# A change to a kernel

A Trainium2 kernel in Tile. Each change is traced through the code before it is run; then its result is given, and at the end why.

## The inputs

From the reference program:

~~~python
D_MODEL = 1024
BATCH = 1
SEQ = 512
DEPTH = 1
CHUNK = 64
EPS = 1e-6
D_A = D_MODEL
CONV_A = 3
D_B = D_MODEL
LRU_HEADS = 16
LRU_BW = D_B // LRU_HEADS
CONV_B = 4
LRU_C = 8.0
D_C = D_MODEL
RWKV_HEAD = 64
RWKV_HEADS = D_C // RWKV_HEAD
R_W = 64
R_A = 64
R_V = 32
R_G = 128
LNX_EPS = RWKV_HEAD * 1e-5
D_FF = 4 * D_MODEL
N_BRANCH = 3
COLS_A = 3 * D_A
COLS_B = 2 * D_B
COLS_GATE = N_BRANCH * D_MODEL
COLS_C = 3 * D_C + R_W + R_A + R_G
N_IN = COLS_A + COLS_B + COLS_GATE + COLS_C
kernel_name = "hybrid_conv_rglru_rwkv7_block"
_drawn_inputs = setup_inputs
def setup_inputs(seed: int = 0) -> dict:
    key = jax.random.key(seed)
    ks = iter(jax.random.split(key, 48))
    L = DEPTH
    def nrm(shape, scale):
        return jax.random.normal(next(ks), shape, jnp.float32) * scale
    def uni(shape, lo, hi):
        return jax.random.uniform(next(ks), shape, jnp.float32, lo, hi)
    rad = uni((L, D_B), 0.9, 0.999)
    lru_a_param = jnp.log(jnp.expm1(-jnp.log(rad)))
    LV = max(L - 1, 0)
    return {
        "x": nrm((BATCH, SEQ, D_MODEL), 1.0),
        "norm1_g": 1.0 + nrm((L, D_MODEL), 0.05),
        "w_in": nrm((L, D_MODEL, N_IN), D_MODEL ** -0.5),
        "merge_b": nrm((L, COLS_GATE), 0.01),
        "conv_a_w": nrm((L, CONV_A, D_A), CONV_A ** -0.5),
        "lru_conv_w": nrm((L, CONV_B, D_B), CONV_B ** -0.5),
        "lru_conv_b": nrm((L, D_B), 0.01),
        "lru_wa": nrm((L, LRU_HEADS, LRU_BW, LRU_BW), LRU_BW ** -0.5),
        "lru_ba": nrm((L, D_B), 0.01),
        "lru_wi": nrm((L, LRU_HEADS, LRU_BW, LRU_BW), LRU_BW ** -0.5),
        "lru_bi": nrm((L, D_B), 0.01),
        "lru_a_param": lru_a_param,
        "rwkv_mu": uni((L, COLS_C), 0.0, 1.0),
        "rwkv_w0": uni((L, D_C), -6.0, 1.0),
        "rwkv_w2": nrm((L, R_W, D_C), 0.1 * R_W ** -0.5),
        "rwkv_a0": nrm((L, D_C), 0.1),
        "rwkv_a2": nrm((L, R_A, D_C), 0.1 * R_A ** -0.5),
        "rwkv_g2": nrm((L, R_G, D_C), R_G ** -0.5),
        "rwkv_kk": 0.85 + nrm((L, D_C), 0.05),
        "rwkv_ka": 1.0 + nrm((L, D_C), 0.05),
        "rwkv_rk": nrm((L, RWKV_HEADS, RWKV_HEAD), 0.1),
        "rwkv_lnx_g": 1.0 + nrm((L, D_C), 0.05),
        "rwkv_lnx_b": nrm((L, D_C), 0.01),
        "rwkv_v0": 1.0 + nrm((LV, D_C), 0.1),
        "rwkv_v1": nrm((LV, D_MODEL, R_V), D_MODEL ** -0.5),
        "rwkv_v2": nrm((LV, R_V, D_C), 0.1 * R_V ** -0.5),
        "w_out": nrm((L, D_MODEL, D_MODEL), D_MODEL ** -0.5),
        "norm2_g": 1.0 + nrm((L, D_MODEL), 0.05),
        "mlp_w1": nrm((L, D_MODEL, D_FF), D_MODEL ** -0.5),
        "mlp_w2": nrm((L, D_FF, D_MODEL), D_FF ** -0.5),
        "final_g": 1.0 + nrm((D_MODEL,), 0.05),
    }
def setup_inputs(seed=0):
    import zlib
    import numpy as np
    out = dict(_drawn_inputs(seed))
    spreads = {}
    factors = {'merge_b': 8.0,
     'lru_conv_b': 8.0,
     'lru_ba': 173.692,
     'lru_bi': 64.0,
     'rwkv_w2': 8.0,
     'rwkv_a0': 5.036,
     'rwkv_a2': 5.255,
     'rwkv_kk': 4.772,
     'rwkv_ka': 4.207,
     'rwkv_lnx_g': 4.028,
     'rwkv_lnx_b': 29.548}
    for name, (base, spread) in spreads.items():
        noise = np.random.default_rng([zlib.crc32(name.encode()), seed]).standard_normal(out[name].shape)
        drawn = base * np.exp(spread * noise) if base else spread * noise
        out[name] = __import__('jax').numpy.asarray(drawn.astype(out[name].dtype))
    for name, factor in factors.items():
        out[name] = (out[name] * factor).astype(out[name].dtype)
    return out
~~~

## The kernel

This version passes the check below. Parts that the changes do not touch are left out, as marked.

~~~python
from contextlib import ExitStack
import numpy as np
import concourse.bass as bass
import concourse.tile as tile
from concourse import mybir
from concourse._compat import with_exitstack
F32 = mybir.dt.float32
F32R = mybir.dt.float32r
I32 = mybir.dt.int32
AF = mybir.ActivationFunctionType
ALU = mybir.AluOpType
AX = mybir.AxisListType.X
PSUM = bass.MemoryType.PSUM
DRAM = bass.MemoryType.DRAM
P = 128
OFF, OFFS, OFFP = 160, 20, 30
CP, CPV, CPI, CPC, CPN = 150, 20, 0, 20, 5
HOT = 6000
N_LA, N_TT, NINV, NG_T, N_LOAD = 8, 1, 24, 4, 6
N_KRV = 22
FILL = {1: (4, 13, 5), 2: (36, 13, 5), 3: (4, 13, 5)}
R0, R1, R2, R3 = 0.85, 0.8, 0.85, 1.6
NWARM = 2
NL, AHEAD = 3, 4
NPAIR, NPS = 16, 8
S = 512
AL, ALM = 256, 2048
D = 1024
KT = 8
NG = 4
NC = 8
L = 64
FF = 4096
NF = FF // P
EPS = 1e-6
LNX_EPS = 64e-5
CW = 0.6065306597126334
GELU_C = 1.5957691216057308
RSQ = 1597463007.0
PAR_N = ["mu_k", "mu_r", "kk", "ka", "rk", "w0", "a0"]
PAR_Q = ["ba", "bi", "mga", "mgb", "mgc", "mu_v", "ca0", "ca1", "ca2", "lc0", "lc1", "lc2", "lc3",
         "lcb", "ap", "lg", "lb"]
PAR = PAR_N + PAR_Q + ["n1", "n2"]
PI = {n: i for i, n in enumerate(PAR)}
HEADS = tuple((x, h) for x in range(8) for h in (1, 0))
def perm_q(q):
    g, h = q // 2, q % 2
    return np.concatenate([np.arange(64) + 64 * (4 * g + 2 * jj + h) for jj in range(2)])
PERM = np.concatenate([perm_q(q) for q in range(8)])
C_B, C_C, C_X, C_XB, C_GB, C_GA = 0, 1024, 2048, 3072, 4096, 5120
C_R, C_K, C_V, C_LR = 8192, 9216, 10240, 11264
def chunk_plan():
    cols, names = [], {}
    def add(name, c):
        names[name] = len(cols)
        cols.append(c)
# ... lines 57 to 71 left out
COLS, CN = chunk_plan()
@with_exitstack
def block_kernel(ctx, tc, xt, win, par, mulr, sw, wout, w1, w2, fg, cst, eyes, out):
    nc = tc.nc
    v, ac, gp, pe, sy = nc.vector, nc.scalar, nc.gpsimd, nc.tensor, nc.sync
    def tt(o, a, b, op):
        return v.tensor_tensor(out=o, in0=a, in1=b, op=op)
    def stt(o, a, s, b, op0, op1):
        return v.scalar_tensor_tensor(out=o, in0=a, scalar=s, in1=b, op0=op0, op1=op1)
    def ts2(o, a, s1, s2, op0, op1):
        return v.tensor_scalar(out=o, in0=a, scalar1=s1, scalar2=s2, op0=op0, op1=op1)
    MUL, ADD, SUB, MAX = ALU.mult, ALU.add, ALU.subtract, ALU.max
    def f(t):
        return t.bitcast(F32)
    cp = ctx.enter_context(tc.tile_pool(name="cp", bufs=1))
    wp = ctx.enter_context(tc.tile_pool(name="wp", bufs=2))
    dp = ctx.enter_context(tc.tile_pool(name="dp", bufs=1, space=DRAM))
    ident = cp.tile([P, P], F32, name="ident")
    bd = cp.tile([P, P], F32R, name="bd")
    mask = cp.tile([P, P], F32, name="mask")
    part = cp.tile([P, len(PAR), KT], F32, name="part")
    mul = cp.tile([P, 2], F32, name="mul")
    epst = cp.tile([P, 1], F32, name="epst")
    x2d = dp.tile([4, P, D], F32, name="x2d")
    pv = lambda n, j: part[:, PI[n], j:j + 1]
    def load_w(src):
        with tc.high_priority(offset=OFF):
            w = new_w()
            sy.dma_start(w[0], src)
            split_w(w, slice(0, D))
            return w
    def new_w():
        return (wp.tile([P, D], F32, tag="raw", name="raw", bufs=2),
                wp.tile([P, D], F32R, tag="whi", name="whi", bufs=3, align_bytes=AL),
                wp.tile([P, D], F32R, tag="wlo", name="wlo", bufs=3, align_bytes=AL))
    def split_w(w, sl):
        raw, hi, lo = w
        ac.copy(hi[:, sl], raw[:, sl])
        tt(lo[:, sl], raw[:, sl], f(hi[:, sl]), SUB)
    def load_half(w, src, i):
        sl = slice(i * S, (i + 1) * S)
        sy.dma_start(w[0][:, sl], src[:, sl])
        split_w(w, sl)
    def wslice(w, kt):
        sl = slice(kt * P, (kt + 1) * P)
        return w[1][:, sl], w[2][:, sl]
    def split(pool, src, tag, rows=slice(0, P), bufs=None):
        th, tl = tag if type(tag) is tuple else (tag + "h", tag + "l")
        hi = pool.tile([P, S], F32R, tag=th, name=th, bufs=bufs)
        lo = pool.tile([P, S], F32R, tag=tl, name=tl, bufs=bufs)
        ac.copy(hi[rows], src)
        tt(lo[rows], src, f(hi[rows]), SUB)
        return hi, lo
    def mm3(ps, wh, wl, xh, xl, start=True, stop=True):
        pe.matmul(ps, wh, xh, start=start, stop=False)
        pe.matmul(ps, wh, xl, start=False, stop=False)
        pe.matmul(ps, wl, xh, start=False, stop=stop)
    def pin(n, mm):
        if not n:
            mm()
            return
        with tc.high_priority(offset=HOT):
            m = mm()
        if m is not None:
            tc.keep_in_program_order(m)
    def rsqrt(x, y, t):
        ts2(y.bitcast(I32), x.bitcast(I32), -0.5, RSQ, MUL, ADD)
        for _ in range(3):
            tt(t, x, y, MUL)
            stt(t, t, -0.5, y, MUL, MUL)
            stt(y, t, 1.5, y, ADD, MUL)
    def rsqrt_rows(pool, o, ps, low, scale=1.0):
        w = pool.tile([P, S], F32, tag="rqw", name="rqw")
        q = pool.tile([P, 3, 16], F32, tag="rqq", name="rqq")
        v.transpose(w, ps)
        wv = w.rearrange("p (b j) -> p b j", j=32)[:, :, 0]
        if scale == 1.0:
            v.tensor_scalar(out=q[:, 0], in0=wv, scalar1=low, scalar2=None, op0=MAX)
        else:
            ts2(q[:, 0], wv, scale, low, MUL, ADD)
        rsqrt(q[:, 0], q[:, 1], q[:, 2])
        v.transpose(o, q[:, 1].unsqueeze(2).to_broadcast([P, 16, 32]))
    ht_ctx = ExitStack()
    htp = ht_ctx.enter_context(tc.tile_pool(name="htp", bufs=1, side="right"))
    hh = htp.tile([P, KT, S], F32R, name="hh", align_bytes=AL)
    hl = htp.tile([P, KT, S], F32R, name="hl", align_bytes=AL)
    ps = ExitStack()
    pp = ps.enter_context(tc.tile_pool(name="pp", bufs=3, space=PSUM))
    pm = ps.enter_context(tc.tile_pool(name="pm", bufs=2, space=PSUM))
    pc = ps.enter_context(tc.tile_pool(name="pc", bufs=1, space=PSUM))
    pro_ctx = ExitStack()
    pro = pro_ctx.enter_context(tc.tile_pool(name="pro", bufs=1, side="right"))
    gr_ctx = ExitStack()
    sp = gr_ctx.enter_context(tc.tile_pool(name="sp", bufs=1))
    HT = S // 2
    def bv_tile(q, dt=F32):
        return sp.tile([P, S], dt, tag=f"bv{q}", name="bv" if dt == F32 else "ml", align_bytes=AL)
    BV = [None] * KT
    lgh, lgl = (sp.tile([P, S], F32R, name=n) for n in ("lgh", "lgl"))
    dv = sp.tile([P, 7, KT], F32, name="dv")
    PL = sp.tile([P, NG, 2, NC], F32, name="PL")
    p1_ctx = ExitStack()
    p1 = p1_ctx.enter_context(tc.tile_pool(name="p1", bufs=1))
    xT = p1.tile([P, KT, S], F32, tag="AXt", name="xT")
    xgh_ = [p1.tile([P, 4, S], F32R, tag=t, name="xgh") for t in ("BKT", "Z")]
    xgh = lambda kt: xgh_[kt // 4][:, kt % 4]
    xgl = pro.tile([P, KT, S], F32R, name="xgl", align_bytes=AL)
    rsb = pro.tile([P, S], F32, name="rsb")
    ones = pro.tile([P, P], F32, name="ones")
    zer = p1.tile([P, S], F32, tag="dg", name="zer")
    gp.memset(zer, 0.0)
    gp.memset(ones, 1.0)
    n1t = pro.tile([P, KT], F32, name="n1t")
# ... lines 185 to 187 left out
    for a, n in ((0, 1), (1, 1), (2, 2)):
        sy.dma_start(xT[:, a:a + n], xt[a:a + n].rearrange("k p t -> p k t"))
    load_half(wlr[0], win[CN[("lr", 0)]], 1)
    for a, n in ((4, 2), (6, 2)):
        sy.dma_start(xT[:, a:a + n], xt[a:a + n].rearrange("k p t -> p k t"))
    wlr.append(new_w())
    for i in range(2):
        load_half(wlr[1], win[CN[("lr", 1)]], i)
    gp.memset(epst[:, 0:1], EPS)
    one = cp.tile([P, 1], F32, name="one")
    gp.memset(one, 1.0)
    wu = pc.tile([P, S], F32, tag="pu", name="wu")
    for i in range(NWARM):
        pe.matmul(wu, ones, zer, start=True, stop=True)
    pst = pm.tile([P, S], F32, tag="pm", name="pst")
    warm = pro.tile([P, 1], F32, name="warm")
    ac.activation(warm, epst[:, 0:1], AF.Tanh)
    t_lr0 = pp.tile([P, S], F32, tag="pp", name="pp")
    sqp_ctx = ExitStack()
    sqp = sqp_ctx.enter_context(tc.tile_pool(name="sqp", bufs=1))
    for kt in range(KT):
        sq = (p1 if kt % 2 else sqp).tile([P, S], F32, tag=f"v{kt // 2 % 2}" if kt % 2 else f"sq{kt // 2}", name="sq")
        ac.activation(xgh(kt), xT[:, kt], AF.Copy, scale=n1t[:, kt:kt + 1])
        stt(xgl[:, kt], xT[:, kt], n1t[:, kt:kt + 1], f(xgh(kt)), MUL, SUB)
        with tc.high_priority(offset=OFFP):
            ac.activation(sq, xT[:, kt], AF.Square)
            if kt % 2 == 1:
                tt(sq, sq, sq_, ADD)
# ... lines 216 to 218 left out
    with tc.high_priority(offset=OFFP):
        rsqrt_rows(pro, rsb, pst, EPS, 1.0 / D)
    c0 = pro.tile([P, P], F32, name="c0")
    sy.dma_start(part, par)
    sy.dma_start(mul, mulr)
    sy.dma_start(c0, cst[:, P:2 * P])
    sy.dma_start(ident, cst[:, 0:P])
    sy.dma_start(mask, cst[:, 2 * P:3 * P])
    def pro_scale():
        for kt in range(KT):
            tt(xT[:, kt], xT[:, kt], rsb, MUL)
            ac.activation(hh[:, kt], xT[:, kt], AF.Copy, scale=n1t[:, kt:kt + 1])
            stt(hl[:, kt], xT[:, kt], n1t[:, kt:kt + 1], f(hh[:, kt]), MUL, SUB)
        ac.copy(bd, c0)
    def proj_raw(w, t):
        for kt in range(KT):
            mm3(t, *wslice(w, kt), xgh(kt), xgl[:, kt], start=kt == 0, stop=kt == KT - 1)
    mpd = dp.tile([KT, P, S], F32, name="mpd")
    axd = dp.tile([NC, P, NG, 2, 4, L], F32, name="axd")
    bkd = dp.tile([NC, P, NG, 2, P], F32, name="bkd")
    rtd = dp.tile([NC, P, NG, 2, L], F32, name="rtd")
    ttd = dp.tile([L, NG, NC * 4, L], F32, name="ttd")
    vtd = dp.tile([NC, L, NG, 4, L], F32, name="vtd")
    lad = [dp.tile([P, 32, 32], F32, name=f"lad{p_}") for p_ in range(2)]
    odd = [dp.tile([L, 32, 32], F32, name=f"odd{p_}") for p_ in range(2)]
    smk = p1.tile([P, S], F32, name="smk")
    gp.memset(smk, 1.0)
    gp.memset(smk.rearrange("p (c t) -> p c t", c=NC)[:, :, 0:1], 0.0)
    def proj(name):
        w = load_w(win[CN[name]])
        t = pp.tile([P, S], F32, tag="pp", name="pp")
        for kt in range(KT):
            wh, wl = wslice(w, kt)
            mm3(t, wh, wl, hh[:, kt], hl[:, kt], start=kt == 0, stop=kt == KT - 1)
            if kt % 2 == 1 and kt < KT - 1:
                yield
        return t
    def drain(gen):
        for _ in gen:
            pass
    def shift(pt, mu, omu, o):
        ac.activation(o, pt, AF.Copy, scale=omu)
        stt(o[:, 1:], pt[:, 0:S - 1], mu, o[:, 1:], MUL, ADD)
    sqp_ctx.close()
    pk_ctx = ExitStack()
    pk = pk_ctx.enter_context(tc.tile_pool(name="pk", bufs=1))
    def W(tag, bufs=1):
        return wk.tile([P, S], F32, tag=tag, name=tag, bufs=bufs)
    def WP(tag, bufs=1):
        return pk.tile([P, S], F32, tag=tag, name=tag, bufs=bufs)
    def unscaled(t, tag):
        o = pro.tile([P, S], F32, tag=tag, name=tag)
        tt(o, t, rsb, MUL)
        return o
    t_lr1 = pp.tile([P, S], F32, tag="pp", name="pp")
    proj_raw(wlr[1], t_lr1)
    omul = p1.tile([P, 2], F32, name="omul")
# ... lines 276 to 286 left out
    t_k0 = pp.tile([P, S], F32, tag="pp", name="pp")
    proj_raw(load_w(win[CN[("k", 0)]]), t_k0)
    t_r0 = pc.tile([P, S], F32, tag="pS", name="r0")
    proj_raw(load_w(win[CN[("r", 0)]]), t_r0)
    ac.activation(lr[0:64], lr[0:64], AF.Tanh)
    lws = p1.tile([P, S], F32R, name="lws")
    las = p1.tile([P, S], F32R, name="las")
# ... lines 294 to 297 left out
    with tc.high_priority(offset=OFFS):
        pro_scale()
    lg = WP("rs")
    shift(unscaled(t_lr1, "us1"), mul[:, 1:2], omul[:, 1:2], lg)
    ac.activation(lg, lg, AF.Tanh, scale=0.5)
    ts2(lg, lg, 0.5, 0.5, MUL, ADD)
    ac.copy(lgh, lg)
# ... lines 305 to 311 left out
    t0, t1, t2 = (p1.tile([P, KT], F32, name=f"spt{i}") for i in range(3))
# ... lines 313 to 315 left out
    v.tensor_scalar(out=t1, in0=t0, scalar1=2.0, scalar2=None, op0=ADD)
    v.reciprocal(t1, t1)
    tt(t0, t0, t1, MUL)
    tt(t1, t0, t0, MUL)
    v.tensor_scalar(out=t2, in0=t1, scalar1=1.0 / 19.0, scalar2=None, op0=MUL)
    for n in range(17, 1, -2):
        stt(t2, t2, 1.0 / n, t1, ADD, MUL)
    stt(t2, t2, 1.0, t0, ADD, MUL)
    v.tensor_scalar(out=t1, in0=apv, scalar1=0.0, scalar2=None, op0=MAX)
    stt(t2, t2, 2.0, t1, MUL, ADD)
    v.tensor_scalar(out=dv[:, N4], in0=t2, scalar1=-4.0, scalar2=None, op0=MUL)
    v.tensor_scalar(out=dv[:, P4], in0=t2, scalar1=4.0, scalar2=None, op0=MUL)
    def load_sw(pool, tag, j, a, n):
        raw = wp.tile([P, 2, P], F32, tag="swr", name="swr", bufs=2)
        sy.dma_start(raw[:, 0:n], sw[j, :, a:a + n])
        hi = pool.tile([P, n, P], F32R, tag=tag + "h", name=tag + "h", bufs=1)
        lo = pool.tile([P, n, P], F32R, tag=tag + "l", name=tag + "l", bufs=1)
        ac.copy(hi, raw[:, 0:n])
        m = tt(lo, raw[:, 0:n], f(hi), SUB)
        if tag == "swc":
            tc.keep_in_program_order(m)
        return hi, lo
    def c3(t):
        return t.rearrange("p (c t) -> p c t", c=NC)
    class G:
        pass
    def krv(g, G_):
        G_.AR = pk.tile([P, 2, NC, 2, L], F32, tag="AR", name="AR")
        G_.BK = pk.tile([P, 2, NC, 2, L], F32, tag="BK", name="BK")
        vs = [p1.tile([P, S], F32, tag=f"v{h}", name=f"v{h}") for h in range(2)]
        for jj in range(2):
# ... lines 347 to 353 left out
            sq = WP("a1")
            ac.activation(sq, ks, AF.Square, scale=pv("kk", j))
            sqh, sql = split(pk, sq, "b")
            yield
# ... lines 358 to 361 left out
            pw = pm.tile([P, S], F32, tag="pm", name="pw")
            pe.matmul(pw, swh[:, 0], lws, start=True, stop=False)
            pe.matmul(pw, swl[:, 0], lws, start=False, stop=True)
            sig = WP("a1")
            ac.activation(sig, pw, AF.Tanh, bias=pv("w0", j), scale=0.5)
            ac.activation(sig, sig, AF.Identity, bias=one[:, 0:1])
            pa = pm.tile([P, S], F32, tag="pm", name="pa")
            pe.matmul(pa, swh[:, 1], las, start=True, stop=False)
            pe.matmul(pa, swl[:, 1], las, start=False, stop=True)
            av = WP("a4")
            ac.activation(av, pa, AF.Tanh, bias=pv("a0", j), scale=0.5)
            yield
            pn = pm.tile([P, S], F32, tag="pm", name="pn")
# ... lines 375 to 377 left out
            rsqrt_rows(pk, kk, pn, 1e-24)
            stt(kk, ks, pv("kk", j), kk, MUL, MUL)
            cum = WP("a2")
            v.tensor_tensor_scan(out=cum, data0=smk, data1=sig, initial=0.0, op0=MUL, op1=ADD)
            PP = pk.tile([P, NC, L + 1], F32, tag="PPt", name="PPt")
            gp.memset(PP[:, :, 0:1], 1.0)
            Pt = PP[:, :, 1:L + 1]
            ac.activation(Pt, c3(cum), AF.Exp, scale=-0.5 * CW)
            v.tensor_copy(PL[:, g, jj], PP[:, :, L])
            pinv = WP("a3")
            ac.activation(pinv, cum, AF.Exp, scale=0.5 * CW)
            stt(G_.AR[:, jj, :, 0], c3(kk), -1.0, PP[:, :, 0:L], MUL, MUL)
            tt(G_.AR[:, jj, :, 1], c3(rs), Pt, MUL)
            t_ = WP("a1")
            stt(t_, av, 1.0, kk, ADD, MUL)
            stt(G_.BK[:, jj, :, 0], c3(t_), 0.5, c3(pinv), MUL, MUL)
            kp = WP("a2")
            ac.activation(kp, av, AF.Identity, scale=pv("ka", j), bias=dvp(OKA, j))
            tt(kp, kp, ks, MUL)
            tt(G_.BK[:, jj, :, 1], c3(kp), c3(pinv), MUL)
            if jj == 0:
                rk = [WP(f"rk{h}") for h in range(2)]
            for h in range(2):
                r = slice(64 * h, 64 * h + 64)
                stt(rk[h][64 * jj:64 * jj + 64], rs[r], part[r, PI["rk"], j:j + 1], kp[r], MUL, MUL)
        for jj in range(2):
            for h in range(2):
# ... lines 405 to 413 left out
        for h in range(2):
            pb = pm.tile([P, S], F32, tag="pm", name="pb")
# ... lines 416 to 420 left out
        for b in range(2):
            pt = pm.tile([P, 2, 2, P], F32, tag="pm", name="pV")
# ... lines 423 to 425 left out
            vt = p1.tile([P, 2, 2, P], F32, tag="vt", name="vt", bufs=2)
# ... lines 427 to 432 left out
    def four_banks(name):
        return [pc.tile([P, 4, P], F32, tag=t, name=name) for t in ("pu", "pS", "py")] + \
            [pm.tile([P, 4, P], F32, tag="pm", name=name)]
    def amat(g, G_):
        G_.AX = p1.tile([P, 2, NC, 4, L], F32, tag="AXt", name="AXt")
# ... lines 438 to 461 left out
        BKT = p1.tile([P, NC, 2, P], F32, tag="BKT", name="BKT")
# ... lines 463 to 469 left out
    def inverse(pr):
        Z = p1.tile([P, 2, 32, 32], F32, tag="Z", name="Z")
        la, xt = Z[:, 0], Z[:, 1]
        dg = p1.tile([P, 32, 32], F32, tag="dg", name="dg")
# ... lines 474 to 476 left out
        for _ in range(N_LA):
# ... lines 478 to 487 left out
        for _ in range(N_TT):
# ... lines 489 to 492 left out
        for _ in range(N_TT):
# ... lines 494 to 500 left out
        for _ in range(NINV):
            yield CPI
        for half in range(2):
            pg = pm.tile([P, 16, 32], F32, tag="pm", name="pG")
# ... lines 505 to 510 left out
        for _ in range(NG_T):
            yield 0
        for half in range(2):
            pg = pm.tile([P, 16, 32], F32, tag="pm", name="pT")
# ... lines 515 to 522 left out
    C = {"St": None, "c": 0}
    def load_chunk(c):
        ax = C["ph2"].tile([P, NG, 2, 4, L], F32, tag="ax", name="ax", bufs=2)
        sv = C["ph2"].tile([P, NG, 4, L], F32, tag="sv", name="sv", bufs=2)
        tc_ = C["ph2"].tile([L, NG, 4, L], F32, tag="tc", name="tc", bufs=2)
        rt = C["ph2"].tile([P, 8, L], F32, tag="rt", name="rt", bufs=2)
        bk = C["ph2"].tile([P, 8, P], F32, tag="bk", name="bk", bufs=2)
# ... lines 530 to 540 left out
    def by_tile(t):
        return t.rearrange("p (g j) v -> p g j v", j=2)
    def chain():
        nxt = load_chunk(0)
        for _ in range(N_LOAD):
            yield CPC
        for c in range(NC):
# ... lines 548 to 551 left out
            pu = pc.tile([P, 8, L], F32, tag="pu", name="pu")
            rows = slice(64, 128) if St is None else slice(0, 128)
            if St is not None:
                v.tensor_copy(sv[0:64, :, 0:2], by_tile(St[0:64]))
                ac.copy(sv[0:64, :, 2:4], by_tile(St[64:128]))
# ... lines 557 to 560 left out
            u0 = C["ph2"].tile([L, NG, 4, L], F32, tag="u0", name="u0")
            v.tensor_copy(u0[:, :, 0:2], by_tile(pu[0:64]))
            ac.copy(u0[:, :, 2:4], by_tile(pu[64:128]))
            py = pc.tile([P, 8, L], F32, tag="py", name="py")
            def out_mm(x, h, w, y, first, last, behind):
                pin(behind, lambda: pe.matmul(py[64 * h:64 * h + 64, x], w, y, start=first and x == 0, stop=last,
                                              skip_group_check=True))
            if St is not None:
                for x, h in HEADS:
                    r = slice(64 * h, 64 * h + 64)
# ... lines 571 to 579 left out
            if c < NC - 1:
                pS = pc.tile([P, 8, L], F32, tag="pS", name="pS")
# ... lines 582 to 585 left out
                Sn = C["ph2"].tile([P, 8, L], F32, tag="St", name="St", bufs=2)
                pl = PL.rearrange("p g j c -> p (g j) c")[:, :, c:c + 1].to_broadcast([P, 8, L])
                if St is None:
                    tt(Sn, pS, pl, MUL)
                else:
                    tm = C["ph2"].tile([P, 8, L], F32, tag="Stm", name="Stm")
                    tt(tm, pS, St, ADD)
                    tt(Sn, tm, pl, MUL)
            for n, (x, h) in enumerate(HEADS):
                g, e = x // 2, 2 * h + x % 2
                out_mm(x, h, ax[:, g, 1, e], sv[:, g, e], St is None, True, n or c < NC - 1)
            ac.copy(C["Y"][:, c], py)
            C["St"] = Sn
# ... lines 599 to 603 left out
    def norm(c_lo, c_hi):
        n = 8 * (c_hi - c_lo)
        Y = C["Y"][:, c_lo:c_hi].rearrange("p c x v -> p (c x) v")
        st = C["ph2"].tile([P, 3, 16], F32, tag="gst", name="gst")
# ... lines 608 to 610 left out
        sq = C["ph2"].tile([P, 16, L], F32, tag="ysq", name="ysq")[:, 0:n]
        ac.activation(sq, Y, AF.Square)
        v.tensor_reduce(out=st[:, 1, 0:n], in_=sq, op=ADD, axis=AX)
        ts2(st[:, 1, 0:n], st[:, 1, 0:n], 1.0 / 64, LNX_EPS, MUL, ADD)
        rsqrt(st[:, 1, 0:n], st[:, 2, 0:n], st[:, 0, 0:n])
        tt(Y, Y, st[:, 2, 0:n].unsqueeze(2).to_broadcast([P, n, L]), MUL)
    def fin_m(g):
        ys = [C["ph2"].tile([P, S], F32, tag="ym", name="ym", bufs=2) for _ in range(2)]
        for th in range(2):
            pt = pm.tile([P, 4, P], F32, tag="pm", name="pYt")
# ... lines 621 to 633 left out
    def gate(q):
        yc = wk.tile([P, S], F32, tag="g3", name="yc")
        gp.dma_start(yc, mpd[q])
        gt = wk.tile([P, S], F32, tag="gc", name="gc")
        t = yield from proj(("gc", q))
        ac.activation(gt, t, AF.Tanh, bias=pv("mgc", q), scale=0.5)
        swh, swl = load_sw(wk, "swc", q, 4, 1)
        pg = pm.tile([P, S], F32, tag="pm", name="pg2")
        mm3(pg, swh[:, 0], swl[:, 0], lgh, lgl)
        stt(gt, gt, 1.0, pg, ADD, MUL)
        GQ[q] = gq_tile(q)
        ac.activation(GQ[q], gt, AF.Copy, scale=dvp(HLG, q))
        stt(gt, BV[q], pv("lb", q), gt, ADD, MUL)
        stt(BV[q], gt, 0.5, yc, MUL, ADD)
        yield
    def ab(q):
# ... lines 650 to 652 left out
        u = W("u1")
        ac.activation(u, px, AF.Identity, scale=pv("lc3", q), bias=pv("lcb", q))
        for n in range(3):
            stt(u[:, 1 + n:], px[:, 0:S - 1 - n], pv(f"lc{2 - n}", q), u[:, 1 + n:], MUL, ADD)
        uh, ul = split(wk, u, "u")
        yield
# ... lines 659 to 663 left out
        t = yield from proj(("gatb", q))
        ac.activation(gt, t, AF.Tanh, bias=pv("mgb", q), scale=0.5)
        stt(gt, gt, 1.0, gb, ADD, MUL)
        yield
        cs = W("g1")
# ... lines 669 to 672 left out
        pga = pm.tile([P, S], F32, tag="pm", name="pga")
        mm3(pga, swh[:, 0], swl[:, 0], uh, ul)
        ga = W("u2")
        ac.activation(ga, pga, AF.Tanh, bias=pv("ba", q), scale=0.5)
        pgi = pm.tile([P, S], F32, tag="pm", name="pgi")
        mm3(pgi, swh[:, 1], swl[:, 1], uh, ul)
        gi = W("u3")
        ac.activation(gi, pgi, AF.Tanh, bias=pv("bi", q), scale=0.5)
        stt(u, gi, 1.0, u, ADD, MUL)
        a = W("u4")
        ac.activation(a, ga, AF.Exp, scale=dvp(N4, q), bias=dvp(N4, q))
        ac.activation(ga, ga, AF.Tanh, scale=dvp(P4, q), bias=dvp(P4, q))
        g2 = W("u3")
        ac.activation(g2, gb, AF.Square)
        ac.activation(g2, g2, AF.Copy, scale=0.044715, bias=1.0)
        tt(g2, g2, gb, MUL)
        ac.activation(g2, g2, AF.Tanh, scale=0.5 * GELU_C)
        stt(gb, g2, 1.0, gt, ADD, MUL)
        a2 = W("u5")
        ac.activation(a2, a, AF.Square)
        stt(ga, a2, 1.0, ga, ADD, MUL)
        ac.activation(ga, ga, AF.Sqrt)
        v.memset(ga[:, 0:1], 1.0)
        tt(u, u, ga, MUL)
        h = W("u5")
        v.tensor_tensor_scan(out=h, data0=a, data1=u, initial=0.0, op0=MUL, op1=ADD)
        stt(gb, gb, 0.125, h, MUL, MUL)
        yield
        xs = W("g3")
# ... lines 702 to 704 left out
        y = W("g3")
        ac.activation(y, cs, AF.Copy, scale=pv("ca2", q))
        stt(y[:, 1:], cs[:, 0:S - 1], pv("ca1", q), y[:, 1:], MUL, ADD)
        stt(y[:, 2:], cs[:, 0:S - 2], pv("ca0", q), y[:, 2:], MUL, ADD)
        yield
        bs = W("u3")
# ... lines 711 to 715 left out
        t = yield from proj(("ga", q))
        ac.activation(gt, t, AF.Tanh, bias=pv("mga", q), scale=0.5)
        stt(y, gt, 1.0, y, ADD, MUL)
        stt(gb, y, 0.5, gb, MUL, ADD)
        gp.dma_start(mpd[q], gb)
        yield
    def chainit(*gens):
        for x_ in gens:
            yield from x_
    def weave(crit, fill, r, base=CP):
        acc, cp = 0.0, base
        while True:
            with tc.high_priority(offset=cp):
                c = next(crit, weave)
            if c is weave:
                break
            cp = base if c is None else c
            acc += r
            while acc >= 1.0:
                acc -= 1.0
                next(fill, None)
    M = {}
    wk_ctx = ExitStack()
    wk = wk_ctx.enter_context(tc.tile_pool(name="wk", bufs=1, side="right"))
    GS = [G() for _ in range(NG)]
# ... lines 741 to 743 left out
        for _ in range(lead):
# ... lines 745 to 747 left out
        for _ in krv(g, GS[g]):
# ... lines 749 to 754 left out
        for _ in range(gap):
# ... lines 756 to 771 left out
    C["ph2"] = ph2_ctx.enter_context(tc.tile_pool(name="ph2", bufs=1))
    GQ = [None] * KT
    def gq_tile(q, dt=F32):
        return C["ph2"].tile([P, S], dt, tag=f"gq{q}", name="gq" if dt == F32 else "mh", align_bytes=AL)
    C["Y"] = C["ph2"].tile([P, NC, 8, L], F32, name="Y")
    ss2 = cp.tile([P, 2, 4], F32, name="ss2")
    h2_ctx, xr_ctx = ExitStack(), ExitStack()
    def fill_chain():
# ... lines 780 to 788 left out
        h2p = h2_ctx.enter_context(tc.tile_pool(name="h2p", bufs=1, side="right"))
        M["h2h"] = h2p.tile([P, KT, S], F32R, name="h2h", align_bytes=ALM)
        M["h2l"] = h2p.tile([P, KT, S], F32R, name="h2l", align_bytes=ALM)
        xrp = xr_ctx.enter_context(tc.tile_pool(name="xrp", bufs=1, side="right"))
        M["xrp"] = xrp
        x2T = M["x2T"] = xrp.tile([P, KT, S], F32, name="x2T")
# ... lines 795 to 802 left out
    def w_out_end(mo, acc):
        x2 = M["x2T"][:, mo]
        tt(x2, acc, x2, ADD)
        hi = M["h2h"][:, mo]
        ac.activation(hi, x2, AF.Copy, scale=pv("n2", mo))
        stt(M["h2l"][:, mo], x2, pv("n2", mo), f(hi), MUL, SUB)
    def w_out():
        for mo in range(KT):
            w = load_w(wout[mo])
            acc = pp.tile([P, S], F32, tag="pp", name="acc")
            for q in range(KT):
                mm3(acc, *wslice(w, q), GQ[q], BV[q], start=q == 0, stop=q == KT - 1)
            w_out_end(mo, acc)
    def to_tokens(th):
        for i in (2 * th, 2 * th + 1):
            for half in range(2):
                tp = pm.tile([P, S], F32, tag="pm", name="tp")
# ... lines 820 to 822 left out
                st = M["xrp"].tile([P, S], F32, tag="st", name="st", bufs=2)
                v.tensor_copy(st, tp)
                gp.dma_start(x2d[i, :, half * S:(half + 1) * S], st)
                sj = M["xrp"].tile([P, S], F32, tag="sj", name="sj")
                ac.activation(sj, tp, AF.Square, accum_out=ss2[:, half, i:i + 1])
                yield
    def token_roots(o):
        q = cp.tile([P, 3, 4], F32, name="rsq")
# ... lines 831 to 833 left out
        ones_r = cp.tile([P, P], F32R, name="ones_r")
        ac.copy(ones_r, one.to_broadcast([P, P]))
        dg = M["xrp"].tile([P, 4, P], F32, tag="sj", name="dgr")
        tt(dg, ident.unsqueeze(1).to_broadcast([P, 4, P]), q[:, 1].unsqueeze(2).to_broadcast([P, 4, P]), MUL)
        hi, lo = (M["xrp"].tile([P, S], F32R, tag="st", name=n, bufs=2) for n in ("dgh", "dgl"))
# ... lines 839 to 841 left out
        for _ in range(5):
            yield
        pr = pm.tile([P, S], F32, tag="pm", name="rt")
# ... lines 845 to 854 left out
    NP_ = NPAIR
    HS = S // 2
    with tc.tile_pool(name="mw", bufs=2) as mw, \
            tc.tile_pool(name="apool", bufs=1) as apool, \
            ExitStack() as apool2:
        def half_tiles(p):
            one_ = [apool.tile([P, 2, HS], F32R if p < NPS else F32, tag="ATh", name="ATh", bufs=NP_ + 1,
                               align_bytes=AL)]
            if p < NPS:
                one_.append(apool.tile([P, 2, HS], F32R, tag="ATl", name="ATl", bufs=NPS, align_bytes=AL))
            two_ = ap2.tile([P, 3, HS], F32, name=f"at2_{p}")
            three_ = ap2.tile([P, 2, HS], F32, name=f"at3_{p}")
            return one_, two_, three_
        def mlp1(t, w, beside=None, keep=False):
            for kt in range(KT):
                wh, wl = wslice(w, kt)
                mm3(t, wh, wl, h2h[:, kt], h2l[:, kt], start=kt == 0, stop=kt == KT - 1)
                if beside and (kt) % 2 == 1:
                    next(beside, None)
            if beside and not keep:
                drain(beside)
        AT, ONE = [None] * NP_, [None] * NP_
        rsb = mw.tile([P, S], F32, tag="rsb", name="rsb2", bufs=1)
        def relu2_row(fi, t):
            r = mw.tile([P, S], F32, tag="r", name="r")
            stt(r, t, 0.0, rsb, MAX, MUL)
            p, odd_ = fi // 2, fi % 2
            if not odd_:
                AT[p] = half_tiles(p)
            t1_, t2_, t3_ = AT[p]
            a12, s2, a22, s3, s4 = t2_[:, 0], t2_[:, 1], t2_[:, 2], t3_[:, 0], t3_[:, 1]
            rv = (r[:, 0:HS], r[:, HS:S])
            if not odd_:
                ONE[p] = mw.tile([P, 2, HS], F32, tag="one", name="one", bufs=1) if p < NPS else t1_[0]
                ac.activation(ONE[p][:, 0], rv[0], AF.Square)
                ac.activation(s3, rv[1], AF.Square)
            else:
                rr = r.rearrange("p (h t) -> p h t", h=2)
                ac.activation(t2_[:, 0:3:2], rr, AF.Square)
                a11, s1 = ONE[p][:, 0], ONE[p][:, 1]
                tt(s1, s3, a22, SUB)
# ... lines 896 to 902 left out
        for fi in range(NF):
            t = pc.tile([P, S], F32, tag=("pu", "pS", "py")[fi], name="p1") if fi < 3 else \
                pp.tile([P, S], F32, tag="pp", name="p1")
# ... lines 906 to 909 left out
            if fi == 3:
                xr_ctx.close()
                ap2 = apool2.enter_context(tc.tile_pool(name="ap2", bufs=1))
            wait_.append((fi, t))
            if fi >= 3:
                for x_ in wait_:
                    relu2_row(*x_)
                wait_.clear()
        ac.activation(epst, epst, AF.Sqrt)
        gp.memset(epst, EPS)
        h2_ctx.close()
        with tc.tile_pool(name="fin", bufs=1, side="right") as fin:
            xr = fin.tile([P, 4, D], F32, name="xr2")
            bank = lambda pool, tag: pool.tile([P, S], F32, tag=tag, name="acc")
            BX = [bank(pp, "pp"), bank(pp, "pp")]
            BZ = [bank(pp, "pp"), bank(pm, "pm")]
            BY = [bank(pm, "pm"), bank(pc, "pu")]
            BW = [bank(pc, "pS"), bank(pc, "py")]
            begun = set()
            H0, H1 = slice(0, S), slice(S, D)
            def prod(b, xs, ws, last=False, tiles=(0, 1)):
                xh, xl = xs
                wh, wl = ws
                for i in tiles:
                    ms = slice(i * P, (i + 1) * P)
                    for n, (x_, w_) in enumerate(((xh, wh), (xl, wh), (xh, wl))):
                        pe.matmul(b[i], x_[:, ms], w_, start=id(b[i]) not in begun, stop=last and n == 2,
                                  skip_group_check=True)
                        begun.add(id(b[i]))
            def fold(b, i, tok, hs):
                if b is BX and hs is H1:
                    tt(xr[:, tok, hs], xr[:, tok, hs], b[i], SUB)
                else:
                    tt(xr[:, tok, hs], b[i], xr[:, tok, hs], ADD)
            def spare(shape, name, dt=F32R):
                return apool.tile(shape, dt, tag="ATl", name=name, bufs=NPS, align_bytes=AL)
            def parts(raw, tag, n):
                hi, lo = (spare([P, n, HS], tag + t) if n == 2 else
                          fin.tile([P, n, HS], F32R, tag=tag + t, name=tag + t, bufs=2, align_bytes=AL)
                          for t in "hl")
                ac.copy(hi, raw)
                tt(lo, raw, f(hi), SUB)
                return [(hi[:, k], lo[:, k]) for k in range(n)]
            def two(w):
                return (w[1][:, H0], w[2][:, H0]), (w[1][:, H1], w[2][:, H1])
            nraw = [0]
            def new_w2():
                nraw[0] += 1
                raw = fin.tile([P, D], F32, tag="raw", name="raw") if nraw[0] % 3 == 0 else \
                    wp.tile([P, D], F32, tag="raw", name="raw", bufs=2)
                return (raw,) + tuple(wp.tile([P, D], F32R, tag=t, name=t, bufs=3, align_bytes=AL)
                                      for t in ("whi", "wlo"))
            TT_ = [None] * NP_
            ev = lambda p: 2 * p
            od_ = lambda p: 2 * p + 1
            def prep1(p):
                with tc.high_priority(offset=OFF):
                    w = new_w2()
                    sy.dma_start(w[0], w2[ev(p)])
                    TT_[p] = mw.tile([P, S], F32, tag="r", name="T") if p < 2 else \
                        mw.tile([P, S], F32, tag="one", name="T", bufs=1) if p == 2 else \
                        apool.tile([P, S], F32, tag="ATh", name="T", bufs=NP_ + 1, align_bytes=AL)
                    tt(TT_[p], w[0][:, H1], w[0][:, H0], ADD)
                    ac.copy(w[1][:, H0], w[0][:, H0])
                    tt(w[2][:, H0], w[0][:, H0], f(w[1][:, H0]), SUB)
                    ac.copy(w[1][:, H1], TT_[p])
                    tt(w[2][:, H1], TT_[p], f(w[1][:, H1]), SUB)
                    if p >= NPS:
                        return w, parts(AT[p][0][0], "a2", 2)
                    h_, l_ = AT[p][0]
                    return w, [(h_[:, k], l_[:, k]) for k in range(2)]
            def prep2(p):
                with tc.high_priority(offset=OFF):
                    w = new_w2()
                    sy.dma_start(w[0][:, H0], w2[od_(p)][:, H0])
                    T = TT_[p]
                    tt(w[0][:, H1], w[0][:, H0], T, ADD)
                    split_w(w, slice(0, D))
                    th, tl = spare([P, S], "th"), spare([P, S], "tl")
                    ac.copy(th, T)
                    tt(tl, T, f(th), SUB)
                    return w, (th, tl), parts(AT[p][1], "a3", 3)
            def prep3(p):
                with tc.high_priority(offset=OFF):
                    w = new_w2()
                    sy.dma_start(w[0][:, H0], w2[od_(p)][:, H1])
                    sy.dma_start(w[0][:, H1], w2[ev(p)][:, H1])
                    tt(w[0][:, H1], w[0][:, H0], w[0][:, H1], ADD)
                    split_w(w, slice(0, D))
                    return w, parts(AT[p][2], "a2", 2)
            def sum2(p):
                if p < NP_:
                    gp.dma_start(TT_[p], w2[od_(p)][:, H1], accum_op=ADD)
            for p in range(NP_):
                w, a_ = prep1(p)
                w0, w1_ = two(w)
                if p % 2 == 0 and p // 2 < 4:
                    sy.dma_start(xr[:, p // 2], x2d[p // 2])
                prod(BX, a_[0], w0, p == NP_ - 1)
                prod(BZ, a_[1], w1_, p == NP_ - 1)
            with tc.high_priority(offset=OFF):
                for i in range(2):
                    fold(BX, i, i, H0)
                    fold(BZ, i, 2 + i, H1)
            for p in range(AHEAD):
                sum2(p)
            for p in range(NP_):
                sum2(p + AHEAD)
                w, t_, a_ = prep2(p)
                w0, w1_ = two(w)
                prod(BY, a_[0], w0, p == NP_ - 1)
                prod(BW, a_[2], w1_, p == NP_ - 1)
                prod(BX, a_[1], t_, p == NP_ - 1)
            with tc.high_priority(offset=OFF):
                for i in range(2):
                    fold(BX, i, i, H1)
                    fold(BY, i, i, H0)
                    fold(BW, i, 2 + i, H0)
            fgt = [fin.tile([P, S], F32, tag="a3h", name="fgt", bufs=2, align_bytes=AL) for _ in range(2)]
            late = []
            for p in range(NP_):
                if p == NP_ // 2:
                    for t, hs in zip(fgt, (H0, H1)):
                        sy.dma_start(t, fg[:, hs].to_broadcast([P, S]))
                w, a_ = prep3(p)
                w0, w1_ = two(w)
                if p < NP_ - NL:
                    prod(BZ, a_[1], w0)
                else:
                    late.append((a_[1], w0))
                prod(BX, a_[0], w1_, p == NP_ - 1)
            with tc.high_priority(offset=OFF):
                for i in range(2):
                    for hs in (H0, H1):
                        fold(BX, i, 2 + i, hs)
            def finish(i, b):
                ss = fin.tile([P, 2], F32, tag="fss", name="fss", bufs=2)
                sd = fin.tile([P, 2], F32, tag="fsd", name="fsd", bufs=2)
                x0, x1 = xr[:, i, H0], xr[:, i, H1]
                o0 = spare([P, S], "x0f", F32)
                ac.activation(spare([P, S], "fj", F32), x0, AF.Square, accum_out=ss[:, 0:1])
                gp.tensor_tensor(out=o0, in0=x0, in1=fgt[0], op=MUL)
                if b is not None:
                    tt(x1, b, x1, ADD)
                ac.activation(spare([P, S], "fj", F32), x1, AF.Square, accum_out=ss[:, 1:2])
                tt(sd[:, 0:1], ss[:, 0:1], ss[:, 1:2], ADD)
                ac.activation(sd[:, 1:2], sd[:, 0:1], AF.Sqrt, bias=epst[:, 0:1], scale=1.0 / D)
                v.reciprocal(sd[:, 0:1], sd[:, 1:2])
                stt(x1, x1, sd[:, 0:1], fgt[1], MUL, MUL)
                sy.dma_start(out[i, :, S:D], x1)
                ac.activation(o0, o0, AF.Copy, scale=sd[:, 0:1])
                ac.dma_start(out[i, :, 0:S], o0)
            for i in range(2):
                finish(2 + i, None)
            for i in range(2):
                for n, (xs, ws) in enumerate(late):
                    prod(BZ, xs, ws, n == NL - 1, (i,))
                finish(i, BZ[i])
        ps.close()
def pack(inp):
    g = {k: np.ascontiguousarray(np.asarray(a)) for k, a in inp.items()}
    z = {}
    z["xt"] = g["x"].reshape(S, D).T.reshape(KT, P, S)
    win = g["w_in"][0]
    cols = np.concatenate(COLS)
    z["win"] = win[:, cols].reshape(KT, P, len(COLS), P).transpose(2, 1, 0, 3).reshape(len(COLS), P, 1024)
    nat = lambda a: a.reshape(KT, P).T
    per = lambda a: a[PERM].reshape(KT, P).T
    mu = g["rwkv_mu"][0]
    vecs = {"mu_k": mu[1024:2048], "mu_r": mu[0:1024], "kk": g["rwkv_kk"][0], "ka": g["rwkv_ka"][0],
            "w0": g["rwkv_w0"][0], "a0": g["rwkv_a0"][0], "rk": g["rwkv_rk"][0].reshape(-1),
            "mu_v": mu[2048:3072], "ap": g["lru_a_param"][0], "lcb": g["lru_conv_b"][0],
            "ba": g["lru_ba"][0], "bi": g["lru_bi"][0], "lg": g["rwkv_lnx_g"][0],
            "lb": g["rwkv_lnx_b"][0], "mga": g["merge_b"][0][0:1024],
            "mgb": g["merge_b"][0][1024:2048], "mgc": g["merge_b"][0][2048:3072],
            "n1": g["norm1_g"][0], "n2": g["norm2_g"][0]}
    for i in range(3):
        vecs[f"ca{i}"] = g["conv_a_w"][0, i]
    for i in range(4):
        vecs[f"lc{i}"] = g["lru_conv_w"][0, i]
    z["par"] = np.stack([(per if n in PAR_Q else nat)(vecs[n]) for n in PAR], axis=1)
    z["mulr"] = mu[3072:3328].reshape(2, P).T
    sw = np.zeros((8, P, 5, P), np.float32)
    g2 = g["rwkv_g2"][0][:, PERM]
    for j in range(8):
        js = slice(j * P, (j + 1) * P)
        sw[j, 0:64, 0] = g["rwkv_w2"][0][:, js]
        sw[j, 64:128, 0] = g["rwkv_w2"][0][:, js]
        sw[j, 0:64, 1] = g["rwkv_a2"][0][:, js]
        sw[j, 64:128, 1] = g["rwkv_a2"][0][:, js]
        sw[j, :, 4] = g2[:, js]
        for jj in range(2):
            hd = PERM[j * P + 64 * jj] // 64
            r = slice(64 * jj, 64 * jj + 64)
            sw[j, r, 2, r] = g["lru_wa"][0, hd]
            sw[j, r, 3, r] = g["lru_wi"][0, hd]
    z["sw"] = sw
    z["wout"] = g["w_out"][0][PERM].reshape(KT, P, KT, P).transpose(2, 1, 0, 3).reshape(KT, P, 1024)
    z["w1"] = g["mlp_w1"][0].reshape(KT, P, NF, P).transpose(2, 1, 0, 3).reshape(NF, P, 1024)
    z["w2"] = g["mlp_w2"][0].reshape(NF, P, 1024)
    z["fg"] = g["final_g"].reshape(1, D)
    cst = np.zeros((P, 3, P), np.float32)
    idx = np.arange(P)
    cst[:, 0] = np.eye(P)
    cst[:, 1] = (idx[:, None] // 64) == (idx[None] // 64)
    s_, t_ = idx[:, None] % 64, idx[None] % 64
    cst[:, 2] = np.where(idx[None] < 64, s_ < t_, s_ <= t_)
    z["cst"] = cst.reshape(P, 3 * P)
    z["eyes"] = np.tile(np.eye(32, dtype=np.float32).reshape(1, 1024), (P, 1))
    return {k: np.ascontiguousarray(a, dtype=a.dtype) for k, a in z.items()}
_NAMES = ["xt", "win", "par", "mulr", "sw", "wout", "w1", "w2", "fg", "cst", "eyes"]
def kernel(**inputs):
# ... lines 1122 to 1126 left out
    for n in _NAMES:
        a = z[n]
        arrays[f"in_{n}"] = a
        args.append(nc.dram_tensor(f"in_{n}", a.shape, mybir.dt.from_np(a.dtype), kind="ExternalInput").ap())
    o = nc.dram_tensor("out_0", (4, P, D), F32, kind="ExternalOutput").ap()
# ... lines 1132 to 1136 left out
~~~

## The check

Each version is built for the chip and then run in the instruction-level simulator with its race detector on. The run must end, and the outputs must be finite and agree with the reference within bounds. A version can fail by a data race, a semaphore race, a deadlock, NaN or inf, wrong values, a read of memory that it has not written, or a refusal by the build. The simulator fills memory that was never written with NaN and refuses most reads of bytes that still belong to an earlier tile. Tile gives a tile its slot at its first write; tiles of one tag take their slots in the order in which the code first writes them, while other ready work may be reordered; a deadlock over slots is found when the kernel is built.

## Change 1, to the kernel above

~~~diff
--- before.py
+++ after.py
@@ -1000,6 +1000,27 @@
             def sum2(p):
                 if p < NP_:
                     gp.dma_start(TT_[p], w2[od_(p)][:, H1], accum_op=ADD)
+            sums = fin.tile([P, 4, 2], F32, name="fss")
+            x0f = [None] * 4
+            def first(i, o):
+                x0f[i] = o
+                junk = mw.tile([P, S], F32, tag="one", name="fj", bufs=1)
+                ac.activation(junk, xr[:, i, H0], AF.Square, accum_out=sums[:, i, 0:1])
+                gp.tensor_tensor(out=o, in0=xr[:, i, H0], in1=fgt[0], op=MUL)
+            def second(i, b):
+                ss, x1, o = sums[:, i], xr[:, i, H1], x0f[i]
+                sd = fin.tile([P, 2], F32, tag="fsd", name="fsd", bufs=2)
+                if b is not None:
+                    tt(x1, b, x1, ADD)
+                junk = mw.tile([P, S], F32, tag="one", name="fj", bufs=1)
+                ac.activation(junk, x1, AF.Square, accum_out=ss[:, 1:2])
+                tt(sd[:, 0:1], ss[:, 0:1], ss[:, 1:2], ADD)
+                ac.activation(sd[:, 1:2], sd[:, 0:1], AF.Sqrt, bias=epst[:, 0:1], scale=1.0 / D)
+                v.reciprocal(sd[:, 0:1], sd[:, 1:2])
+                stt(x1, x1, sd[:, 0:1], fgt[1], MUL, MUL)
+                sy.dma_start(out[i, :, S:D], x1)
+                ac.activation(o, o, AF.Copy, scale=sd[:, 0:1])
+                ac.dma_start(out[i, :, 0:S], o)
             for p in range(NP_):
                 w, a_ = prep1(p)
                 w0, w1_ = two(w)
@@ -1031,6 +1052,9 @@
                 if p == NP_ // 2:
                     for t, hs in zip(fgt, (H0, H1)):
                         sy.dma_start(t, fg[:, hs].to_broadcast([P, S]))
+                if p == NP_ // 2 + 2:
+                    for i in range(2):
+                        first(i, mw.tile([P, S], F32, tag="r", name="x0f"))
                 w, a_ = prep3(p)
                 w0, w1_ = two(w)
                 if p < NP_ - NL:
@@ -1042,29 +1066,14 @@
                 for i in range(2):
                     for hs in (H0, H1):
                         fold(BX, i, 2 + i, hs)
-            def finish(i, b):
-                ss = fin.tile([P, 2], F32, tag="fss", name="fss", bufs=2)
-                sd = fin.tile([P, 2], F32, tag="fsd", name="fsd", bufs=2)
-                x0, x1 = xr[:, i, H0], xr[:, i, H1]
-                o0 = spare([P, S], "x0f", F32)
-                ac.activation(spare([P, S], "fj", F32), x0, AF.Square, accum_out=ss[:, 0:1])
-                gp.tensor_tensor(out=o0, in0=x0, in1=fgt[0], op=MUL)
-                if b is not None:
-                    tt(x1, b, x1, ADD)
-                ac.activation(spare([P, S], "fj", F32), x1, AF.Square, accum_out=ss[:, 1:2])
-                tt(sd[:, 0:1], ss[:, 0:1], ss[:, 1:2], ADD)
-                ac.activation(sd[:, 1:2], sd[:, 0:1], AF.Sqrt, bias=epst[:, 0:1], scale=1.0 / D)
-                v.reciprocal(sd[:, 0:1], sd[:, 1:2])
-                stt(x1, x1, sd[:, 0:1], fgt[1], MUL, MUL)
-                sy.dma_start(out[i, :, S:D], x1)
-                ac.activation(o0, o0, AF.Copy, scale=sd[:, 0:1])
-                ac.dma_start(out[i, :, 0:S], o0)
             for i in range(2):
-                finish(2 + i, None)
+                first(2 + i, spare([P, S], "x0f", F32))
+            for i in range(2):
+                second(2 + i, None)
             for i in range(2):
                 for n, (xs, ws) in enumerate(late):
                     prod(BZ, xs, ws, n == NL - 1, (i,))
-                finish(i, BZ[i])
+                second(i, BZ[i])
         ps.close()
 def pack(inp):
     g = {k: np.ascontiguousarray(np.asarray(a)) for k, a in inp.items()}
~~~

### Trace

1. The diff, hunk by hunk.
 - Hunk 1 adds `sums` (`fin`, [P,4,2] F32, name `fss`), the list `x0f`, and functions `first` and `second`. Their junk tiles are `mw` tag `one`, bufs=1, [P,S] F32.
 - Hunk 2, in the third product loop at `p == NP_ // 2 + 2` = 10, calls `first(0, ...)` and `first(1, ...)` with outputs in `mw` tag `r`.
 - Hunk 3 removes `finish` with its `fss`, `x0f` and `fj` tiles. It calls `first(2..3)` on spare tiles (tag `ATl`, 8 slots), then `second(2)`, `second(3)`, and after the late BZ products `second(0)`, `second(1)`.

2. Is `xr[:, 0:2, H0]` final when `first` reads it at p = 10? Writers of token 0 and 1, half H0: the DMA from `x2d`; after loop one `fold(BX, i, i, H0)`; after loop two `fold(BY, i, i, H0)`. After loop two, `fold(BX, i, i, H1)` goes to the other half and `fold(BW, i, 2 + i, H0)` to tokens 2 and 3. After loop three, the folds are `fold(BX, i, 2 + i, hs)`, tokens 2 and 3 only. The last BZ sum is added in `second` by `tt(x1, b, x1, ADD)` with `x1 = xr[:, i, H1]`. No writer of H0 of tokens 0 and 1 follows p = 10 in code order, so moving the square and the product there gives the same numbers.

3. Tokens 2 and 3: `first(2 + i, ...)` stands after the `fold(BX, i, 2 + i, hs)` block. H0 has received BW and BX, H1 has received BZ (loop one) and BX. Both halves are final, as they were for `finish(2 + i, None)`.

4. `fgt[0]`: who writes it before p = 10? `sy.dma_start(t, fg[:, hs].to_broadcast([P, S]))` at p = 8, earlier in code, so the read in `gp.tensor_tensor` depends on that DMA. `fgt` is assigned after `first` is defined, but before it is called; a closure resolves the name at the call. Its slots are tag `a3h`, bufs=2, whose earlier tenants are the `hi` parts of `prep2`; the last, p = 15, is read by products in loop two. No `a3h` tile comes after `fgt`, so its long life blocks nobody.

5. Tag `r` in `mw`, 2 slots of 2048 B. Tenants in order: rows `r` of `relu2_row`, `TT_[0]`, `TT_[1]`, then the two `x0f` tiles. Could a `TT_` be alive? `TT_[0]` and `TT_[1]` are read last in `prep2(0)` and `prep2(1)` (`ac.copy(th, T)`, `tt(tl, T, f(th), SUB)`, `tt(w[0][:, H1], w[0][:, H0], T, ADD)`); `sum2(0)` and `sum2(1)` precede those in code. All are loop two. The `x0f` tiles stay until `ac.dma_start(out[i, :, 0:S], o)` in `second(0)` and `second(1)`, and no third tile of the tag follows. Two tiles, two slots: that fits, with no cycle.

6. Tag `one`, one slot. Tenants: `ONE[p]` ([P,2,HS] F32 = 2048 B), `TT_[2]`, then eight junks ([P,S] F32 = 2048 B). `TT_[2]` is read last in `prep2(2)`. The junk order is first(0), first(1), first(2), first(3), second(2), second(3), second(0), second(1). Each junk has one access, the ACT write, so its release depends on that activation alone.
 Can the order cycle? first(0) waits on loop-two folds; first(2) waits on the loop-three BX fold; second(0) waits on the late BZ product of tile 0. Nothing in loop three or the late products reads a junk, `sums` or an `x0f`, so no early junk waits on something a later junk must supply. The chain runs forward only.

7. Tag `ATl`, 8 slots. Near the end, `prep3` calls `parts(AT[p][2], "a2", 2)`, two spares per p. `late` keeps `a_[1]`, both hi and lo, for p = 13, 14, 15: six slots held until the late BZ products. That leaves two. The p = 12 pair is released once `prod(BZ, a_[1], w0)` and `prod(BX, a_[0], w1_)` have run, as 12 < 13. Then `first(2)` and `first(3)` take exactly two. Does anything need a ninth? Junks no longer use this tag and `second` asks for no spare, so after the two x0f tiles there is no further `ATl` request. Six plus two is eight, and the fit is exact.
 The late weights sit in `whi`/`wlo`, bufs=3, with NL = 3, and no `new_w2` follows p = 15; that is untouched.

8. `sums`: each of the four tokens has two columns. `first(i)` writes `sums[:, i, 0:1]` by `accum_out`; `second(i)` writes `ss[:, 1:2]` with `ss = sums[:, i]` and then reads both. Both writes precede `tt(sd[:, 0:1], ss[:, 0:1], ss[:, 1:2], ADD)` for the same i, so no NaN column is read. Indexing by integer and then slicing is already done by `h_[:, k]` followed by `x_[:, ms]` in `prod`. The single buffer carries no rotation. Space: 32 B per partition replaces two `fss` buffers; the growth is none.

9. Operand legality. The GpSimd product reads `xr`, `fgt[0]` and writes `x0f`, all SBUF, so the rule that GpSimd has no PSUM access is not touched. The ACT square reads SBUF and writes SBUF with a [P,1] accumulator output. `tt(x1, b, x1, ADD)` has one PSUM input, within the limit the Trainium skill states on its PSUM page.

10. PSUM: BZ[0] comes from `pp` and BZ[1] from `pm`, so `second(0, BZ[0])` reads one bank while TensorE writes the other for tile 1. The products of tile i stand before `second(i, BZ[i])`, hence the read waits on them. Bank use is as before.

11. New neighbours on the queues. GpSimd: before the two new products come the `sum2` DMAs of loop two; all their consumers, the `prep2` steps, precede. Waiting there for `fgt` delays no other GpSimd user in loop three, which has none. ACT: the two squares at p = 10 sit among the `prep3` copies, which carry `tc.high_priority(offset=OFF)`; a square waits on folds of loop two, which do not depend on loop three copies. The removed `finish` took no explicit waits with it; Tile derives the semaphores from the accesses.

12. Values in `second`: the in-place scale `ac.activation(o, o, AF.Copy, scale=sd[:, 0:1])` uses `o = x0f[i]`, set by `first(i)` for i = 0..3, all four called before. `sd` keeps bufs=2. The arithmetic per token matches the removed function. A body left out is `relu2_row` in part; its printed lines use `r` and `one` with the same sizes and counts.

13. Weighing: no suspicion survived. The riskiest new access is the early read of `xr[:, i, H0]` at p = 10 with its long-lived `r` tile; it is closed by `fold(BY, i, i, H0)` standing before loop three and by the later folds going to `2 + i`. The tightest count is the eight `ATl` slots, closed by the junk tiles having moved to tag `one`. The forecast is a pass.

Verdict before the run: it passes the check (chance of passing: 93 in 100).

### Result

The version passed the check.

## Why change 1 passed

A near version deadlocked:

~~~text
DeadlockException: Deadlock detected!
Tile fss_7953 (needed by I-9148, InstActivation from kernel.py::1008) is waiting for a slot of tag 'fss' (without tag= or offset=, a tile's tag is its name) of pool 'fin' (bufs=1); all of that tag's slots are held by fss_7952.
If the tiles on a line above must be live at the same time, raise bufs= for their tag or give some of them another tag.
  line 1141, in kernel: with tile.TileContext(nc) as tc:
~~~

From that version to this one:

~~~diff
--- before.py
+++ after.py
@@ -1001,13 +1001,13 @@
                 if p < NP_:
                     gp.dma_start(TT_[p], w2[od_(p)][:, H1], accum_op=ADD)
-            sums = [fin.tile([P, 2], F32, name="fss") for _ in range(4)]
+            sums = fin.tile([P, 4, 2], F32, name="fss")
             x0f = [None] * 4
             def first(i, o):
                 x0f[i] = o
                 junk = mw.tile([P, S], F32, tag="one", name="fj", bufs=1)
-                ac.activation(junk, xr[:, i, H0], AF.Square, accum_out=sums[i][:, 0:1])
+                ac.activation(junk, xr[:, i, H0], AF.Square, accum_out=sums[:, i, 0:1])
                 gp.tensor_tensor(out=o, in0=xr[:, i, H0], in1=fgt[0], op=MUL)
             def second(i, b):
-                ss, x1, o = sums[i], xr[:, i, H1], x0f[i]
+                ss, x1, o = sums[:, i], xr[:, i, H1], x0f[i]
                 sd = fin.tile([P, 2], F32, tag="fsd", name="fsd", bufs=2)
                 if b is not None:
~~~

The change most easily breaks at the lifetime of the per-token sums. The old `finish` wrote and consumed its `ss` within one call, under `bufs=2`. The split keeps four sums alive: `first(0)` and `first(1)` write theirs at p = 10, `first(2)` and `first(3)` after the loop, and the first read is `tt(sd[:, 0:1], ss[:, 0:1], ss[:, 1:2], ADD)` in `second`.

The line that holds it is `sums = fin.tile([P, 4, 2], F32, name="fss")`: one tile, one slot, eight columns, each token using its own two through `sums[:, i]`.

The near version had `[fin.tile([P, 2], F32, name="fss") for _ in range(4)]`. Without `tag=`, the message says, the tag is the name, so four tiles shared `fss` in a pool with `bufs=1`. The message has `fss_7953`, needed by an `InstActivation`, waiting while `fss_7952` holds the only slot. Likely these are tokens 1 and 0: token 0's sum is released only after its read in `second(0, BZ[0])`, while token 1's first write is the square in `first(1)`, and the square of `second(0)` that this read waits for takes the one slot of tag `one` only after the junk of `first(1)`. The rule, from the message: tiles of one tag that live together need as many slots.

On a chip. No chip run of this version is shown, and a pass in the simulator leaves that open.

The trace in hindsight. Step 8 decided it: one buffer for four tokens, so "The single buffer carries no rotation." The near version's deadlock confirms that rotation there was the risk, though the step did not name the four-tile alternative. Step 11 stands: apart from the two products of `first`, the printed loop three holds no GpSimd work.

Recounts: junk writes 4 + 4 = 8; `ATl` slots 3 × 2 + 2 = 8; `sums` 4 × 2 × 4 = 32 B. In step 5, "All are loop two" is false for `sum2(0)` and `sum2(1)`, which `for p in range(AHEAD)` issues before loop two; the slot count is unchanged. The pass settles the doubts on tags `r`, `one` and `ATl` for the build and simulator. Step 12 leans partly on `relu2_row`, partly left out.

To carry over. When a per-item function is split so that every item's first half runs before the second halves, count how many of each small tile now live together against that tag's slots, an untagged tile's tag being its name.
